# Transformer block with two attention kinds and a routed expert layer

A Trainium2 kernel in Tile, and a series of changes to it. Each change is traced through the code, then its result is given.

The kernel normalises 512 tokens, projects them with float32r high and low splits, runs differential and then stick-breaking attention, and ends with a 32-expert routed layer of 64 slots per expert. `Weave` interleaves projection bundles with attention tasks: each tick runs the delayed steps that are due and then one bundle. TensorE fills PSUM banks of the tags `mm`, `tr`, `sc` and `o`, ScalarE and VectorE evacuate them, GpSimd masks and takes powers, and most loads go out on sync. Expert weights pass through a ring of 16 slots, most of which reuse the buffers of the attention phase. Tile derives the waits from the tiles that each instruction reads and writes, and hands a slot on after the last access to its tile.

## The inputs

The reference program's inputs, by name, type and shape:

~~~text
x: float32 [1, 512, 1024]
g_attn: float32 [1, 1024]
w_in: float32 [1, 1024, 3072]
qn_g: float32 [1, 64]
kn_g: float32 [1, 64]
lam_q1: float32 [1, 64]
lam_k1: float32 [1, 64]
lam_q2: float32 [1, 64]
lam_k2: float32 [1, 64]
subln_g: float32 [1, 128]
sb_out_g: float32 [1, 64]
rel_bias: float32 [32, 4]
w_o: float32 [1, 1024, 1024]
g_ffn: float32 [1, 1024]
w_router_g: float32 [1, 1024, 4]
b_router_g: float32 [1, 4]
w_router_e: float32 [1, 1024, 32]
b_router_e: float32 [1, 32]
w1: float32 [1, 32, 1024, 512]
w3: float32 [1, 32, 1024, 512]
w2: float32 [1, 32, 512, 1024]
~~~

## The kernel

This version passes the check below. Parts that the changes do not touch are left out, as marked.

~~~python
from contextlib import ExitStack
import numpy as np
import concourse.bass as bass
import concourse.tile as tile
from concourse import mybir
from concourse._compat import with_exitstack
F32 = mybir.dt.float32
F32R = mybir.dt.float32r
BF16 = mybir.dt.bfloat16
I32 = mybir.dt.int32
U32 = mybir.dt.uint32
AF = mybir.ActivationFunctionType
ALU = mybir.AluOpType
AX = mybir.AxisListType
PSUM = bass.MemoryType.PSUM
DRAM = bass.MemoryType.DRAM
P = 128
SEQ = 512
D = 1024
NT = SEQ // P
KC = D // P
NE = 32
HID = 512
SLOTS = 64
EPS = 1e-6
BIG = 1e30
class Weave:
    def __init__(self):
        self.gens, self.due, self.tick = [], [], 0
    def add(self, gen):
        self.gens.append(gen)
    def later(self, n, fn):
        self.due.append((self.tick + n, fn))
    def chain(self, *stages):
        n = 0
        for d, fn in stages:
            n += d
            self.later(n, fn)
    def step(self):
        self.tick += 1
        now = sorted((d for d in self.due if d[0] <= self.tick), key=lambda d: d[0])
        self.due = [d for d in self.due if d[0] > self.tick]
        for _, fn in now:
            fn()
        while self.gens:
            try:
                next(self.gens[0])
                return True
            except StopIteration:
                self.gens.pop(0)
        return False
    def fill(self, n):
        for _ in range(n):
            self.step()
    def flush(self):
        while self.due:
            now, self.due = sorted(self.due, key=lambda d: d[0]), []
            for _, fn in now:
                fn()
@with_exitstack
def tile_block(ctx: ExitStack, tc: tile.TileContext, a: dict, out: bass.AP):
    nc = tc.nc
    const = ctx.enter_context(tc.tile_pool(name="const", bufs=1, side="left"))
    dram = ctx.enter_context(tc.tile_pool(name="dram", bufs=1, space=DRAM))
    psum = ctx.enter_context(tc.tile_pool(name="psum", bufs=2, space=PSUM))
    def bank(tag, shape=(P, 512), name=None):
        return psum.tile(list(shape), F32, tag=tag, name=name or f"ps_{tag}")
    pool_w8 = tc.alloc_tile_pool(name="w8", bufs=1, side="left", reuse_waits="tile")
    pool_q8 = tc.alloc_tile_pool(name="q8", bufs=1, side="left", reuse_waits="tile")
    pool_raw = tc.alloc_tile_pool(name="raw", bufs=1, side="left", reuse_waits="tile")
    pool_at = tc.alloc_tile_pool(name="at", bufs=1, side="left", reuse_waits="tile")
    pool_mx = tc.alloc_tile_pool(name="mx", bufs=1, side="right", reuse_waits="tile")
    mixh = pool_mx.tile([P, NT, KC, P], F32R, name="mixh")
    mixl = pool_mx.tile([P, NT, KC, P], F32R, name="mixl")
    pool_mx.seal()
    pool_ht = tc.alloc_tile_pool(name="ht", bufs=1, side="right", reuse_waits="tile")
# ... lines 77 to 81 left out
    def quad(tag, dt=F32R):
        return pool_q8.tile([P, 2, 2, SEQ], dt, tag=tag, name=tag, bufs=2)
# ... lines 84 to 91 left out
    COLS = {}
# ... lines 93 to 96 left out
    ORDER = [(g, n, j) for g in ("da", "sb") for j in range(2) for n in ("q", "k", "v")]
    N_IN = len(ORDER)
    KF = 6
    PIECES = [(i, w_in[:, k:k + 2, COLS[c]:COLS[c] + 256], k // 2) for i, c in enumerate(ORDER)
# ... lines 101 to 104 left out
    def load_w():
        if len(raw) < len(PIECES):
            i, src, n = PIECES[len(raw)]
            raw[i, n] = pool_raw.tile([P, 2, 256], F32, tag="w_raw", name="w_raw", bufs=4)
            nc.sync.dma_start(raw[i, n], src)
    def split_pieces(i, eng):
        wh = pool_w8.tile([P, 2048], F32R, tag="w_h", name="w_h", bufs=2)
        wl = pool_w8.tile([P, 2048], F32R, tag="w_l", name="w_l", bufs=2)
        if i == N_IN + 4:
            wh, wl = (w.rearrange("p (k c) -> p k c", k=2) for w in (wh, wl))
            part = lambda w, n: w[:, :, 256 * n:256 * n + 256]
        else:
            wh, wl = (w.rearrange("p (k c) -> p k c", c=256) for w in (wh, wl))
            part = lambda w, n: w[:, 2 * n:2 * n + 2]
        split[i] = (wh, wl)
        def high(n):
            nc.scalar.copy(part(wh, n), raw[i, n])
        def low(n):
            eng.tensor_tensor(part(wl, n), raw[i, n], part(wh, n).bitcast(F32), op=ALU.subtract)
            load_w()
        return [lambda f=f, n=n: f(n) for j, _, n in PIECES if j == i for f in (high, low)]
    nc.sync.dma_start(x_t[0], x_in[0])
    ga = a["g_attn"]
    nc.scalar.dma_start(g_all, bass.AP(tensor=ga.tensor, offset=ga.offset, ap=[[0, P], [1, D]]))
    gqk = const.tile([P, 2], F32, name="gqk")
    gsub = const.tile([P, 1], F32, name="gsub")
    gsb = const.tile([P, 1], F32, name="gsb")
    col = lambda ap, n: bass.AP(tensor=ap.tensor, offset=ap.offset, ap=[[1, n], [1, 1]])
    for m in range(2):
        rows = slice(64 * m, 64 * m + 64)
        nc.scalar.dma_start(gqk[rows, 0:1], col(a["qn_g"], 64))
        nc.scalar.dma_start(gqk[rows, 1:2], col(a["kn_g"], 64))
    load_w()
    load_w()
    nc.sync.dma_start(x_t[1], x_in[1])
    load_w()
    load_w()
    for t in range(2, NT):
        nc.sync.dma_start(x_t[t], x_in[t])
    ident = const.tile([P, P], F32, name="ident")
    ones_f = const.tile([P, P], F32, name="ones_f")
    nc.vector.memset(ones_f, 1.0)
    nc.gpsimd.affine_select(ident, ones_f, pattern=[[1, P]], compare_op=ALU.is_equal, fill=0.0,
                            base=0, channel_multiplier=-1)
    neg_half = const.tile([P, 8], F32, name="neg_half")
    nc.gpsimd.memset(neg_half, -0.5)
    def rstd_of(dst, ss, n, w):
        nc.vector.tensor_scalar(ss, ss, 1.0 / n, EPS, op0=ALU.mult, op1=ALU.add)
        nc.gpsimd.tensor_tensor(dst, ss, neg_half[:, :w], op=ALU.pow)
    hTh = pool_ht.tile([P, NT, KC, P], F32R, name="hTh")
    hTl = pool_ht.tile([P, NT, KC, P], F32R, name="hTl")
    sqs = [quad("kh", F32).rearrange("p a b c -> p a (b c)") for _ in range(2)]
    sqs = [sqs[t // 2][:, t % 2] for t in range(NT)]
    rs0 = const.tile([P, NT], F32, name="rs0")
    def square(t):
        ss = const.tile([P, 1], F32, tag="ss1", name="ss1", bufs=2)
        nc.scalar.activation(sqs[t], x_t[t], AF.Square, accum_out=ss)
        rstd_of(rs0[:, t:t + 1], ss, D, 1)
    def scale(t):
        for h in range(2):
            cs = slice(h * 512, h * 512 + 512)
            nc.vector.scalar_tensor_tensor(sqs[t][:, cs], x_t[t][:, cs], rs0[:, t:t + 1], g_all[:, cs],
                                           op0=ALU.mult, op1=ALU.mult)
    def turn_x(t, *between):
        for h in range(2):
            pb = bank("tr")
            for k in range(4):
                c = (4 * h + k) * P
                nc.tensor.transpose(pb[:, k * P:(k + 1) * P], sqs[t][:, c:c + P], ident)
            ph = pb.rearrange("p (k t) -> p k t", k=4)
            dh = hTh[:, t, 4 * h:4 * h + 4]
            nc.scalar.copy(dh, ph)
            for f in between[h:h + 1]:
                f()
            nc.vector.tensor_tensor(hTl[:, t, 4 * h:4 * h + 4], ph, dh.bitcast(F32),
                                    op=ALU.subtract)
    nc.gpsimd.tensor_scalar(gqk[:, 0:1], gqk[:, 0:1], -0.125, None, op0=ALU.mult)
    first = split_pieces(0, nc.gpsimd)
    high, low = first[0::2], first[1::2]
    square(0)
    high[0](), high[1](), low[0]()
    scale(0)
    square(1)
# ... lines 188 to 192 left out
    lamv = pool_at.tile([P, 4, 64], F32, name="lamv")
    rb = pool_at.tile([32, 4], F32, name="rb")
    bt = pool_q8.tile([P, 4, 512], F32, tag="bt", name="bt")
    vdram = dram.tile([4, P, 640], F32, name="vdram")
    def small_loads():
        nc.sync.dma_start(rb, a["rel_bias"])
        nc.sync.dma_start(oh_rel, a["rel_onehot"])
        for m in range(2):
            nc.sync.dma_start(gsb[64 * m:64 * m + 64], col(a["sb_out_g"], 64))
        nc.sync.dma_start(gsub, col(a["subln_g"], 128))
        for i, n in enumerate(("lam_q1", "lam_k1", "lam_q2", "lam_k2")):
            s = a[n]
            nc.sync.dma_start(lamv[:, i], bass.AP(tensor=s.tensor, offset=s.offset, ap=[[0, P], [1, 64]]))
    def bias_rows():
        nc.vector.tensor_scalar(gsub, gsub, 0.8, None, op0=ALU.mult)
# ... lines 208 to 212 left out
    def with_split(i, bundles, at=(5, 6, 7, 8, 9, 10, 11, 12)):
        todo = None
        for n, b in enumerate(bundles):
            if n == at[0]:
                todo = split_pieces(i + 1, nc.vector)
            if n in at and todo:
                todo.pop(0)()
            yield b
        for f in todo or []:
            f()
    def rows_bundles(lh, ll, w, t0, pb, order, first_k=True, last_k=True):
        wh, wl = w
        for u in range(2):
# ... lines 226 to 242 left out
    def halves(e):
        return slice(64 * e, 64 * e + 64), slice(64 - 64 * e, 128 - 64 * e)
    def put_q(qs, src, gain=None):
        g = [1.0 if gain is None else gain[halves(e)[0]] for e in range(2)]
        for e in range(2):
            hi, lo = halves(e)
            nc.scalar.activation(qs(hi, e), src(hi), AF.Copy, scale=g[e])
        def low():
            for e in range(2):
                hi, lo = halves(e)
                nc.vector.scalar_tensor_tensor(qs(lo, e), src(hi), g[e], qs(hi, e).bitcast(F32), op0=ALU.mult,
                                               op1=ALU.subtract)
        wv.chain((1, low))
    def put_k(kh, kl, src, gain=None):
        g = [1.0 if gain is None else gain[halves(e)[0]] for e in range(2)]
        for e in range(2):
            hi, lo = halves(e)
            nc.scalar.activation(kh(hi, e), src(hi), AF.Copy, scale=g[e])
        def low():
            for e in range(2):
                hi, lo = halves(e)
                nc.vector.scalar_tensor_tensor(kl(hi, e), src(hi), g[e], kh(hi, e).bitcast(F32), op0=ALU.mult,
                                               op1=ALU.subtract)
        def twin():
            for e in range(2):
                hi, lo = halves(e)
                nc.scalar.copy(kh(lo, e), kh(hi, e).bitcast(F32))
                nc.vector.tensor_copy(kl(lo, e), kl(hi, e).bitcast(F32))
        wv.chain((1, low), (1, twin))
    def make_v(i, res):
        v = pool_at.tile([P, NT, 256], F32, tag="v", name="v", bufs=2)
        res["v"] = v
        for t0 in (0, 2):
            pb = bank("mm", (P, 2, 256))
            yield from rows_bundles(hTh, hTl, split[i], t0, pb, range(KC))
            nc.scalar.copy(v[:, t0:t0 + 2], pb)
    def make_sb(i, n, res):
        if n == "q":
            res["q"] = quad("qs")
        else:
            res["k"] = quad("kh"), quad("kl")
        for c in range(2):
            pb = bank("mm")
            yield from cols_bundles(split[i], c, pb)
            src = lambda rows, pb=pb: pb[rows]
            if n == "q":
                put_q(lambda r, e, c=c: res["q"][r, e, c], src)
            else:
                put_k(lambda r, e, c=c: res["k"][0][r, e, c], lambda r, e, c=c: res["k"][1][r, e, c], src)
            yield
    def make_da(i, n, res):
        if n == "q":
            res["q"] = quad("qs")
        else:
            res["k"] = quad("kh"), quad("kl")
        for t0 in (0, 2):
            pb = bank("mm", (P, 2, 256))
            yield from rows_bundles(hTh, hTl, split[i], t0, pb, range(KC))
            flat = pb.rearrange("p u (g d) -> p (u g) d", d=64)
            sq = pool_at.tile([P, 8, 64], F32, tag="qn", name="qn", bufs=2)
            ss = const.tile([P, 8], F32, tag="ss8", name="ss8", bufs=2)
            rs = const.tile([P, 8], F32, tag="rs8", name="rs8", bufs=2)
            nc.scalar.activation(sq, flat, AF.Square)
            def total(ss=ss, sq=sq, rs=rs):
                nc.vector.reduce_sum(ss, sq, axis=AX.X)
                rstd_of(rs, ss, 64, 8)
            def norm(sq=sq, flat=flat, rs=rs):
                nc.vector.tensor_tensor(sq, flat, rs.unsqueeze(2).to_broadcast([P, 8, 64]), op=ALU.mult)
            def turn(t0=t0, sq=sq):
                sqf = sq.rearrange("p (u h g) d -> p u h (g d)", u=2, h=2)
                pt = bank("tr", (P, 2, 256))
                for h in range(2):
                    for u in range(2):
                        nc.tensor.transpose(pt[:, h, u * P:(u + 1) * P], sqf[:, u, h], ident)
                cs = slice(t0 * P, (t0 + 2) * P)
                src = lambda rows: pt[rows]
                if n == "q":
                    put_q(lambda r, e: res["q"][r, e, :, cs], src, gqk[:, 0:1])
                else:
                    put_k(lambda r, e: res["k"][0][r, e, :, cs], lambda r, e: res["k"][1][r, e, :, cs], src,
                          gqk[:, 1:2])
            wv.chain((1, total), (4, norm), (3, turn))
    def mix_out(*parts):
        for dh, dl, pb, gain in parts:
            nc.scalar.activation(dh, pb, AF.Copy, scale=gain)
        def low():
            for dh, dl, pb, gain in parts:
                nc.vector.scalar_tensor_tensor(dl, pb, gain, dh.bitcast(F32), op0=ALU.mult, op1=ALU.subtract)
        wv.chain((1, low))
    def scores(r, c, e, i):
        n = (i + 1) * P
        kh, kl = r["k"]
        q = r["q"][:, e, c, i * P:(i + 1) * P]
        pb = bank("sc")
        nc.tensor.matmul(pb[:, :n], lhsT=q, rhs=kl[:, e, c, :n], start=True, stop=False)
        nc.tensor.matmul(pb[:, :n], lhsT=q, rhs=kh[:, e, c, :n], start=False, stop=True)
        return pb
    def transposed(src, i, pool):
        n = (i + 1) * P
        pb = bank("tr")
        for j in range(i + 1):
            nc.tensor.transpose(pb[:, j * P:(j + 1) * P], src[:, j * P:(j + 1) * P], ident)
        dst = pool.tile([P, NT, P], F32, tag="pT", name="pT", bufs=3)
        nc.scalar.copy(dst[:, :i + 1], pb[:, :n].rearrange("p (j t) -> p j t", t=P))
        return dst
    def head_norm(o, src, sq, groups, width, after):
        ss = const.tile([P, 8], F32, tag="ho", name="ho", bufs=2)[:, :groups]
        rs = const.tile([P, 8], F32, tag="hr", name="hr", bufs=2)[:, :groups]
        nc.scalar.activation(sq, src, AF.Square)
        def total():
            nc.vector.reduce_sum(ss, sq, axis=AX.X)
            rstd_of(rs, ss, width, groups)
        def norm():
            nc.vector.tensor_tensor(o, src, rs.unsqueeze(2).to_broadcast([P, groups, width]), op=ALU.mult)
        wv.chain((1, total), (4, norm), (3, after))
    def sb_tasks(pool, j, r, rows):
        sigs, ats, pos = {}, {}, {}
        def weights(c, i, e):
            n = (i + 1) * P
            z = scores(r, c, e, i)
            sig, nsig = (pool.tile([P, SEQ + 1], F32, tag="p", name="p", bufs=8) for _ in range(2))
            nc.scalar.activation(nsig[:, :n], z[:, :n], AF.Sigmoid, scale=-0.125)
            nc.scalar.activation(sig[:, :n], z[:, :n], AF.Sigmoid, scale=0.125)
            nc.gpsimd.memset(nsig[:, n:n + 1], 1.0)
            nc.gpsimd.affine_select(nsig[:, i * P:n], nsig[:, i * P:n], pattern=[[-1, P]],
                                    compare_op=ALU.is_gt, fill=1.0, base=0, channel_multiplier=1)
            nc.gpsimd.affine_select(sig[:, i * P:n], sig[:, i * P:n], pattern=[[-1, P]],
                                    compare_op=ALU.is_gt, fill=0.0, base=0, channel_multiplier=1)
            rev = nsig[:, n::-1]
            nc.vector.tensor_tensor_scan(rev, rev, ones_f[:, 0:1].to_broadcast([P, n + 1]), 1.0,
                                         op0=ALU.mult, op1=ALU.mult)
            nc.gpsimd.tensor_tensor(sig[:, :n], sig[:, :n], nsig[:, 1:n + 1], op=ALU.mult)
            sigs[c, i, e] = sig
        def values(c, i, e):
            if (i, e) == (rows[c][0], 0):
                pos[c] = bank("o", (P, NT, 2, 64))
            at = ats.pop((c, i, e))
            for s in range(i + 1):
                for u in range(2):
                    nc.tensor.matmul(pos[c][64 * u:64 * u + 64, i, e], lhsT=at[:, s, 64 * u:64 * u + 64],
                                     rhs=r["v"][:, s, P * c + 64 * e:P * c + 64 * e + 64], start=(s == 0),
                                     stop=(s == i))
            if (i, e) == (rows[c][-1], 1):
                o = pool_at.tile([P, 8, 64], F32, tag="on", name="on", bufs=2)
                def turn():
                    pb = bank("tr")
                    for t in range(NT):
                        nc.tensor.transpose(pb[:, t * P:(t + 1) * P],
                                            o[:, 2 * t:2 * t + 2].rearrange("p e d -> p (e d)"), ident)
                    ck = 4 + 2 * j + c
                    mix_out((mixh[:, :, ck], mixl[:, :, ck], pb.rearrange("p (t q) -> p t q", q=P), gsb))
                head_norm(o, pos[c].rearrange("p t e d -> p (t e) d"), o, 8, 64, turn)
        def turn_w(c, i, e):
            ats[c, i, e] = transposed(sigs.pop((c, i, e)), i, pool)
        return [(weights, None, turn_w, values, (c, i, e)) for c in range(2) for i in rows[c] for e in range(2)]
    neg_lam = const.tile([P, 1], F32, name="neg_lam")
    def make_lambda():
        s2 = const.tile([P, 2], F32, name="lam_s")
        lp = const.tile([P, 64], F32, name="lam_p")
# ... lines 402 to 407 left out
    def da_tasks(pool, j, r):
        ps, ws, rcs, pos, outs = {}, {}, {}, {}, {}
        def weights(i, h):
            n = (i + 1) * P
            mn = const.tile([P, 2], F32, tag="mn", name="mn", bufs=4)
            sm = const.tile([P, 2], F32, tag="sm", name="sm", bufs=4)
            rc = const.tile([P, 2], F32, tag="rc", name="rc", bufs=4)
            cf = const.tile([P, 1], F32, tag="cf", name="cf", bufs=4)
            p = []
            for m in range(2):
                z = scores(r, h, m, i)
                e = pool.tile([P, SEQ + 1], F32, tag="p", name="p", bufs=8)
                nc.vector.tensor_tensor_reduce(e[:, :n], z[:, :n], bt[:, 2 * j + h, 384 - i * P:512],
                                               scale=1.0, scalar=3e38, op0=ALU.add, op1=ALU.min,
                                               accum_out=mn[:, m:m + 1])
                nc.scalar.activation(e[:, :n], e[:, :n], AF.Exp, bias=mn[:, m:m + 1], scale=-1.0,
                                     accum_out=sm[:, m:m + 1])
                p.append(e)
            ps[i, h] = (p, sm, rc, cf)
        def combine(i, h):
            n = (i + 1) * P
            p, sm, rc, cf = ps[i, h]
            nc.vector.reciprocal(rc, sm)
            nc.vector.scalar_tensor_tensor(cf, sm[:, 0:1], neg_lam, rc[:, 1:2], op0=ALU.mult, op1=ALU.mult)
            nc.vector.scalar_tensor_tensor(p[0][:, :n], p[1][:, :n], cf, p[0][:, :n], op0=ALU.mult,
                                           op1=ALU.add)
        def turn_w(i, h):
            ws[i, h] = transposed(ps[i, h][0][0], i, pool)
        def values(i, h):
            if i % 2 == 0 and h == 0:
                pos[i // 2] = bank("o", (P, 2, 2, P))
                outs[i // 2] = pool_at.tile([P, 2, 2, P], F32, tag="on", name="on", bufs=2)
            po, o = pos[i // 2][:, h, i % 2], outs[i // 2][:, h, i % 2]
            w = ws.pop((i, h))
            for s in range(i + 1):
                nc.tensor.matmul(po, lhsT=w[:, s], rhs=r["v"][:, s, h * P:(h + 1) * P],
                                 start=(s == 0), stop=(s == i))
            nc.scalar.activation(o, po, AF.Copy, scale=ps.pop((i, h))[2][:, 0:1])
            if i % 2 == 1 and h == 1:
                o4 = outs[i // 2].rearrange("p h u d -> p (h u) d")
                sq = pool.tile([P, 4, P], F32, tag="osq", name="osq", bufs=1)
                def turn():
                    pb = bank("tr", (P, 2, 2, P))
                    for hh in range(2):
                        for u in range(2):
                            nc.tensor.transpose(pb[:, hh, u], o4[:, 2 * hh + u], ident)
                    ts_ = slice(i - 1, i + 1)
                    mix_out(*((mixh[:, ts_, 2 * j + hh], mixl[:, ts_, 2 * j + hh], pb[:, hh], gsub)
                              for hh in range(2)))
                head_norm(o4, o4, sq, 4, P, turn)
        return [(weights, combine, turn_w, values, (i, h)) for i in range(NT) for h in range(2)]
    def attention(tasks, fills, lag):
        for n in range(len(tasks) + 4):
            for m in range(n):
                if m < len(tasks) and m + lag(m) == n:
                    tasks[m][2](*tasks[m][4])
            if n < len(tasks):
                tasks[n][0](*tasks[n][4])
            for m in range(n):
                if m < len(tasks) and m + lag(m) + 1 == n:
                    tasks[m][3](*tasks[m][4])
            k = fills(n)
            wv.fill(k // 2)
            if 0 <= n - 1 < len(tasks) and tasks[n - 1][1]:
                tasks[n - 1][1](*tasks[n - 1][4])
            wv.fill(k - k // 2)
    res = {(g, j): {} for g in ("sb", "da") for j in range(2)}
    for i, (g, n, j) in enumerate(ORDER):
        r = res[g, j]
        gen = make_v(i, r) if n == "v" else (make_sb(i, n, r) if g == "sb" else make_da(i, n, r))
        wv.add(with_split(i, gen))
    w1 = a["w1"][0].rearrange("e (h p r) f -> e h p (r f)", h=2, p=P)
    w3 = a["w3"][0].rearrange("e (h p r) f -> e h p (r f)", h=2, p=P)
    w2 = a["w2"][0].rearrange("e (h j p) d -> e h p j d", h=2, p=P)
    w2c = a["w2"][0].rearrange("e (j p) (c d) -> e c p j d", p=P, c=2)
    NP = NE // 2
    pools = {"w8": pool_w8, "q8": pool_q8}
    slots, ring = [("xs", "e0", 1), ("xs", "e1", 1), ("q8", "bt", 1)], [0]
    slots += [("q8", tag, 2) for tag in ("qs", "kl", "kh", "qs", "kl", "kh")]
    slots += [("n", f"n{i}", 1) for i in range(3)]
    slots += [("w8", tag, 2) for tag in ("w_h", "w_l", "w_h", "w_l")]
    def slot_tile(i):
        pool, tag, bufs = slots[i % len(slots)]
        return pools[pool].tile([P, 2048], F32, tag=tag, name=tag, bufs=bufs)
    def ring_tile():
        ring[0] += 1
        return slot_tile(ring[0] - 1)
    def load_parts(p):
        keys = [(n, h, e) for n in ("w1", "w3", "w2") for h in range(2) for e in range(2)]
        t = {}
        for n, h, e in keys:
            t[n, h, e] = ring_tile()
            if n != "w2":
                nc.sync.dma_start(t[n, h, e], (w1 if n == "w1" else w3)[2 * p + e, h])
            else:
                src = w2c if p == NP - 1 else w2
                nc.sync.dma_start(t[n, h, e].rearrange("p (j d) -> p j d", j=4 if p == NP - 1 else 2),
                                  src[2 * p + e, h])
            yield t
        yield t
    loads = load_parts(0)
    x_tile = []
    def open_x():
        pool_ht.release()
        pools["xs"] = tc.alloc_tile_pool(name="xs", bufs=1, side="right", reuse_waits="tile")
        xs = pools["xs"].tile([P, NT, D], F32, name="xs")
        for t in range(NT):
            nc.sync.dma_start(xs[:, t], x_in[t])
        x_tile.append(xs)
        next(loads), next(loads)
        pools["xs"].seal()
    def add_x(t0, nt, c0, pb):
        w = 512 // nt
        acc = x_tile[0][:, t0:t0 + nt, c0:c0 + w]
        nc.vector.tensor_tensor(acc, pb, acc, op=ALU.add)
    def out_first(c):
        if c == 0:
            open_x()
        for t0 in (0, 2):
            pb = bank("mm", (P, 2, 256))
            yield from rows_bundles(mixh, mixl, split[N_IN + c], t0, pb, range(KF))
            add_x(t0, 2, 256 * c, pb)
    for c in range(4):
        wv.add(with_split(N_IN + c, out_first(c), at=(2, 3, 4, 5, 6, 7, 8, 9)))
    pool_w = tc.alloc_tile_pool(name="pw", bufs=1, side="left", reuse_waits="tile")
    small_loads()
    wv.fill(2)
    turn_x(1)
    scale(2)
    square(3)
    wv.fill(4)
    turn_x(2)
    scale(3)
    wv.fill(4)
    turn_x(3)
    wv.fill(8)
    bias_rows()
    wv.fill(8)
    nc.sync.dma_start(bt, bass.AP(tensor=vdram.tensor, offset=vdram.offset + 127,
                                    ap=[[639, P], [640 * P, 4], [1, 512]]))
    wv.fill(20)
    nc.vector.memset(bt[0:64, :, 448:512], BIG)
    make_lambda()
    wv.fill(2)
    up, down = tuple(range(NT)), tuple(reversed(range(NT)))
    tasks = (da_tasks(pool_w, 0, res["da", 0]) + da_tasks(pool_w, 1, res["da", 1])
             + sb_tasks(pool_w, 0, res["sb", 0], (up, up)) + sb_tasks(pool_w, 1, res["sb", 1], (up, down)))
    attention(tasks, lambda n: 6 if n < 16 else 2 if n < 32 else 3 if n < 48 else 2, lambda n: 2 if n < 16 else 3)
    while wv.step():
        pass
    wv.flush()
    xs = x_tile[0]
    h2h = mixh.rearrange("p t (h r) q -> p t h (r q)", h=2)
    h2l = mixl.rearrange("p t (h r) q -> p t h (r q)", h=2)
    pool_w.release()
    pool_at.release()
    pool_r = tc.alloc_tile_pool(name="rt", bufs=1, side="left", reuse_waits="tile")
    pools["n"] = tc.alloc_tile_pool(name="experts", bufs=1, side="right", reuse_waits="tile")
    for tiles in loads:
        pass
    pools["n"].seal()
    gfp = pool_r.tile([P, 2, 4], F32, name="gfp")
    nc.sync.dma_start(gfp, a["g_ffn"][0].rearrange("(h p r) -> p h r", h=2, p=P))
    h2t = pool_r.tile([P, D], F32, name="h2t")
    gf_bc = h2t
    gf = a["g_ffn"]
    nc.sync.dma_start(gf_bc, bass.AP(tensor=gf.tensor, offset=gf.offset, ap=[[0, P], [1, D]]))
    wr = pool_r.tile([P, KC, 36], F32, name="wr")
    rbias = pool_r.tile([P, 36], F32, name="rbias")
    raw_r = {}
    for n, c0, w in (("w_router_g", 0, 4), ("w_router_e", 4, 32)):
        raw_r[n] = pool_r.tile([P, 2, 4 * w], F32, name=f"raw_{n}")
        nc.sync.dma_start(raw_r[n], a[n][0].rearrange("(h p r) c -> p h (r c)", h=2, p=P))
    for s, c0, n in ((a["b_router_g"], 0, 4), (a["b_router_e"], 4, 32)):
        nc.sync.dma_start(rbias[:, c0:c0 + n], bass.AP(tensor=s.tensor, offset=s.offset, ap=[[0, P], [1, n]]))
    gf_all = pool_r.tile([P, 2, 4, P], F32, name="gf_all")
    nc.gpsimd.tensor_copy(gf_all, gf_bc.rearrange("p (h b r) -> p h r b", h=2, r=4))
    for n, c0, w in (("w_router_g", 0, 4), ("w_router_e", 4, 32)):
        nc.vector.tensor_tensor(wr[:, :, c0:c0 + w], raw_r[n].rearrange("p h (r c) -> p (h r) c", r=4),
                                gfp.rearrange("p h r -> p (h r)").unsqueeze(2).to_broadcast([P, KC, w]),
                                op=ALU.mult)
    x2T = {}
    lg = pool_r.tile([P, NT, 36], F32, name="lg")
    ssq = pool_r.tile([P, NT, 2], F32, name="ssq")
    rstd2 = pool_r.tile([P, NT], F32, name="rstd2")
    sq2 = pool_r.tile([P, 512], F32, name="sq2")
    def half_done(t, h):
        xh = xs[:, t, h * 512:(h + 1) * 512]
        nc.scalar.activation(sq2, xh, AF.Square, accum_out=ssq[:, t, h:h + 1])
        pb = bank("tr")
# ... lines 598 to 600 left out
        x2T[2 * t + h] = pool_raw.tile([P, 4, P], F32, tag="w_raw", name="x2T", bufs=4)
        nc.scalar.copy(x2T[2 * t + h], pb.rearrange("p (k t) -> p k t", k=4))
    def norm_done(t):
        ss = const.tile([P, 1], F32, tag="ss1", name="ss1", bufs=2)
        nc.vector.tensor_tensor(ss, ssq[:, t, 0:1], ssq[:, t, 1:2], op=ALU.add)
        rstd_of(rstd2[:, t:t + 1], ss, D, 1)
    def logits(t):
        pl = bank("sc", (P, 36))
        for k in range(KC):
            nc.tensor.matmul(pl, lhsT=x2T[2 * t + k // 4][:, k % 4], rhs=wr[:, k], start=(k == 0), stop=(k == KC - 1))
        nc.vector.scalar_tensor_tensor(lg[:, t], pl, rstd2[:, t:t + 1], rbias, op0=ALU.mult, op1=ALU.add)
# ... lines 612 to 644 left out
    small = lambda shape, name, dt=F32: const.tile(list(shape), dt, name=name)
    tmp = lambda shape, name, dt=F32: pool_r.tile(list(shape), dt, name=name)
# ... lines 647 to 687 left out
    nc.vector.tensor_tensor(act, a12[:, 0], a12[:, 1], op=ALU.add)
    act_b = tmp([P, NT, NE], "act_b", BF16)
    nc.vector.tensor_copy(act_b, act)
    pr = bank("o", (P, NT + 1, NE))
    for t in range(NT):
        for s in range(t):
# ... lines 694 to 697 left out
    make_h2(NT - 1, nc.vector)
    rank = small([P, NT, NE], "rank")
    nc.vector.scalar_tensor_tensor(rank, pr[:, :NT], 1.0, act, op0=ALU.add, op1=ALU.mult)
    def wk(tag, shape, dt=F32, bufs=1):
        return work.tile(list(shape), dt, tag=tag, name=tag, bufs=bufs)
    def one_hot(rk):
        oh = wk("oh", [P, NT, 2, SLOTS], F32R)
        nc.vector.tensor_tensor(oh, rk.unsqueeze(3).to_broadcast([P, NT, 2, SLOTS]),
                                iota_s.unsqueeze(1).unsqueeze(1).to_broadcast([P, NT, 2, SLOTS]),
                                op=ALU.is_equal)
        return oh
    def dispatch(oh, gt):
        ohs = [oh[:, t].rearrange("p e s -> p (e s)") for t in range(NT)]
        d = {"xt": wk("xt", [P, KC, P])}
        for t in range(NT):
            nc.scalar.copy(turner[:, t, P:P + 4], gt[:, t])
        def gather():
            st = wk("st", [P, 2, 512])
            for h in range(2):
                pb = bank("tr")
                for t in range(NT):
                    nc.tensor.matmul(pb, lhsT=ohs[t], rhs=h2l[:, t, h], start=(t == 0), stop=False)
                    nc.tensor.matmul(pb, lhsT=ohs[t], rhs=h2h[:, t, h], start=False, stop=(t == NT - 1))
                    if t == NT - 1:
                        nc.scalar.copy(st[:, h], pb)
                    if t % 2 == 1:
                        yield
            for h in range(2):
                pb = bank("tr", (P, 4, P))
                for r in range(4):
                    nc.tensor.transpose(pb[:, r], st[:, h, r * P:(r + 1) * P], ident)
                nc.scalar.copy(d["xt"][:, 4 * h:4 * h + 4], pb)
                yield
        def finish():
            oht = wk("oht", [P, NT, P], F32R, bufs=2)
            gsl = const.tile([P, 1], F32, tag="gsl", name="gsl", bufs=2)
            g4 = const.tile([P, NT, 4], F32, tag="g4", name="g4", bufs=2)
            for u in range(2):
                pb = bank("tr", (P, 2, 256))
                for t in range(2):
                    nc.tensor.matmul(pb[:, t, :P + 4], lhsT=ohs[2 * u + t], rhs=turner[:, 2 * u + t], start=True,
                                     stop=True)
                nc.scalar.copy(oht[:, 2 * u:2 * u + 2], pb[:, :, :P])
                nc.vector.tensor_copy(g4[:, 2 * u:2 * u + 2], pb[:, :, P:P + 4])
            for e in range(2):
                rows = slice(64 * e, 64 * e + 64)
                nc.vector.reduce_sum(gsl[rows], g4[rows, :, 2 * e:2 * e + 2], axis=AX.XY)
            d["oht"], d["gsl"] = oht, gsl
        d["gather"], d["finish"] = gather, finish
        return d
    def hidden(t, d, fetch=None):
        xt = d["xt"]
        ph = {}
        for n in ("w1", "w3"):
            ph[n] = bank("mm")
            for h in range(2):
# ... lines 754 to 772 left out
    def put_y(yh, yl, py, gsl):
        nc.scalar.activation(yh, py, AF.Copy, scale=gsl)
        nc.vector.scalar_tensor_tensor(yl, py, gsl, yh.bitcast(F32), op0=ALU.mult, op1=ALU.subtract)
    def new_y():
        return wk("yh", [P, 2, 512], F32R), wk("yl", [P, 2, 512], F32R)
    def outputs(t, ht, gsl, fetch=None):
        py = [bank("sc") for _ in range(2)]
        for h in range(2):
# ... lines 781 to 792 left out
    def combine_half(y, oht, c, store=False):
        yh, yl = y
        for t_ in range(NT):
            pc = bank("o")
            nc.tensor.matmul(pc, lhsT=oht[:, t_], rhs=yl[:, c], start=True, stop=False)
            nc.tensor.matmul(pc, lhsT=oht[:, t_], rhs=yh[:, c], start=False, stop=True)
            acc = xs[:, t_, c * 512:(c + 1) * 512]
            nc.vector.tensor_tensor(acc, pc, acc, op=ALU.add)
            if store:
                nc.sync.dma_start(out[0, t_ * P:(t_ + 1) * P, c * 512:(c + 1) * 512], acc)
            yield
# ... lines 804 to 809 left out
    nc.scalar.activation(e2[:, :, 0], e2[:, :, 0], AF.Exp)
    nc.vector.scalar_tensor_tensor(den, e2[:, :, 0], 1.0, gs, op0=ALU.add, op1=ALU.mult)
    nc.vector.reciprocal(den, den)
    nc.vector.tensor_tensor(e2[:, :, 1], e2[:, :, 0], den, op=ALU.mult)
    nc.vector.tensor_tensor(a12[:, 0], a12[:, 0], den.unsqueeze(2).to_broadcast([P, NT, NE]), op=ALU.mult)
    nc.vector.tensor_tensor(a12[:, 1], a12[:, 1], e2[:, :, 1:2].to_broadcast([P, NT, NE]), op=ALU.mult)
    nc.vector.tensor_tensor(gate, a12[:, 0], a12[:, 1], op=ALU.add)
    cmax = tmp([P, 1], "cmax")
    nc.vector.reduce_max(cmax, pr[:, NT], axis=AX.X)
    cint = small([P, 1], "cint", I32)
    nc.vector.tensor_scalar(cint, cmax, -1.0, None, op0=ALU.add)
    nc.vector.tensor_scalar(cint, cint, 6, None, op0=ALU.arith_shift_right)
    gate_hl = small([P, NT, NE, 2], "gate_hl", F32R)
    nc.vector.tensor_copy(gate_hl[:, :, :, 0], gate)
    nc.vector.tensor_tensor(gate_hl[:, :, :, 1], gate, gate_hl[:, :, :, 0].bitcast(F32), op=ALU.subtract)
    turner = small([P, NT, P + 4], "turner", F32R)
    nc.vector.tensor_copy(turner[:, :, :P], ident.unsqueeze(1).to_broadcast([P, NT, P]))
    pool_r.release()
    pool_raw.release()
    work = tc.alloc_tile_pool(name="work", bufs=1, side="left", reuse_waits="tile")
    def overflow():
        turn = [0]
        spares = [i for i in range(len(slots) - 12) if slots[(ring[0] + i) % len(slots)][2] == 1]
        def spare():
            turn[0] += 1
            return slot_tile(ring[0] + spares[(turn[0] - 1) % len(spares)])
        with tc.If(rounds > 0):
            with tc.For_i(0, rounds, 1):
                nc.vector.tensor_scalar(rank, rank, -float(SLOTS), None, op0=ALU.add)
                with tc.For_i(0, NP, 1) as iv:
                    rk, gt = wk("ork", [P, NT, 2]), wk("ogt", [P, NT, 2, 2])
                    nc.vector.tensor_copy(rk, rank[:, :, bass.ds(iv * 2, 2)])
                    nc.vector.tensor_copy(gt, gate_hl[:, :, bass.ds(iv * 2, 2)].bitcast(F32))
                    dd = dispatch(one_hot(rk), gt.rearrange("p t e h -> p t (e h)"))
                    run(dd["gather"]())
                    dd["finish"]()
                    t = {}
                    def fetch(n, h, e):
                        t[n, h, e] = spare()
                        if n == "w2":
                            nc.sync.dma_start(t[n, h, e].rearrange("p (j d) -> p j d", j=2),
                                              w2[bass.ds(iv * 2 + e, 1), h].rearrange("o p j d -> p (o j) d"))
                        else:
                            src = w1 if n == "w1" else w3
                            nc.sync.dma_start(t[n, h, e],
                                              src[bass.ds(iv * 2 + e, 1), h].rearrange("o p f -> p (o f)"))
                    ht = turn_hidden(hidden(t, dd, fetch))
                    y = outputs(t, ht, dd["gsl"], fetch)
                    for c in range(2):
                        run(combine_half(y, dd["oht"], c))
    def run(*gens):
        gens = list(gens)
        while gens:
            for g in list(gens):
                try:
                    next(g)
                except StopIteration:
                    gens.remove(g)
    def pair_dispatch(p):
        oh = one_hot(rank[:, :, 2 * p:2 * p + 2])
        return dispatch(oh, gate_hl[:, :, 2 * p:2 * p + 2].bitcast(F32).rearrange("p t e h -> p t (e h)"))
# ... lines 871 to 875 left out
    for p in range(NP):
# ... lines 877 to 879 left out
        if last:
# ... lines 881 to 886 left out
            d["finish"]()
        else:
            for nxt in ahead if p == 0 else load_parts(p + 1):
                pass
        sl = hidden(tiles, d)
        nd = None if p >= NP - 2 else pair_dispatch(p + 1)
        g = nd["gather"]() if nd else iter(())
        run(*([combine_half(prev[0], prev[1], 0)] if prev else []), (next(g) for _ in range(4 if nd else 0)))
        ht = turn_hidden(sl)
        run(*([combine_half(prev[0], prev[1], 1)] if prev else []), g)
        if nd:
            nd["finish"]()
        if not last:
            prev = outputs(tiles, ht, d["gsl"]), d["oht"]
            tiles, d = nxt, nd
    yh, yl = new_y()
    for c in range(2):
        py = bank("sc")
        for j in range(4):
            for e in range(2):
                nc.tensor.matmul(py[64 * e:64 * e + 64], lhsT=ht[:, j, 64 * e:64 * e + 64],
                                 rhs=tiles["w2", c, e][:, j * 512:(j + 1) * 512], start=(j == 0), stop=(j == 3))
        put_y(yh[:, c], yl[:, c], py, d["gsl"])
        run(combine_half((yh, yl), d["oht"], c, store=True))
    pools["n"].release()
    pools["xs"].release()
    pool_mx.release()
    work.release()
    pool_q8.release()
    pool_w8.release()
_STARTS = [(-511, 15), (-90, 14), (-63, 13), (-45, 12), (-31, 11), (-22, 10), (-15, 9), (-11, 8),
           (-7, 7), (-6, 6), (-5, 5), (-4, 4), (-3, 3), (-2, 2), (-1, 1), (0, 0),
           (1, 17), (2, 18), (3, 19), (4, 20), (5, 21), (6, 22), (7, 23), (8, 24), (12, 25), (16, 26),
           (23, 27), (32, 28), (46, 29), (64, 30), (91, 31)]
def rel_onehot():
    rel = np.arange(-511, 129)
    oh = np.zeros((32, 640), np.float32)
    for i, (s, b) in enumerate(_STARTS):
        e = _STARTS[i + 1][0] if i + 1 < len(_STARTS) else 129
        oh[b, (rel >= s) & (rel < e)] = 1.0
    return oh
_INS = ['x', 'g_attn', 'w_in', 'qn_g', 'kn_g', 'lam_q1', 'lam_k1', 'lam_q2', 'lam_k2', 'subln_g',
        'sb_out_g', 'rel_bias', 'w_o', 'g_ffn', 'w_router_g', 'b_router_g', 'w_router_e', 'b_router_e',
        'w1', 'w3', 'w2']
def kernel(**inputs):
    import concourse.bacc as bacc
# ... lines 933 to 937 left out
    for n, v in data.items():
        arrays[f"in_{n}"] = v
        aps[n] = nc.dram_tensor(f"in_{n}", v.shape, mybir.dt.from_np(v.dtype), kind="ExternalInput").ap()
    out = nc.dram_tensor("out", (1, SEQ, D), F32, kind="ExternalOutput").ap()
# ... lines 942 to 946 left out
~~~

## The check

Each version is built for the chip and then run in the instruction-level simulator with its race detector on. The run must end, and the outputs must be finite and agree with the reference within bounds. A version can fail by a data race (a PSUM bank conflict among them), a semaphore race, a deadlock, NaN or inf, wrong values, a read of memory that it has not written, or a refusal by the build. The simulator fills memory that was never written with NaN and refuses most reads of bytes that still belong to an earlier tile. Tile gives a tile its slot at its first write; tiles of one tag take their slots in the order in which the code first writes them, while other ready work may be reordered; a deadlock over slots is found when the kernel is built.

## Change 1, to the kernel above

~~~diff
--- before.py
+++ after.py
@@ -552,7 +552,7 @@
     up, down = tuple(range(NT)), tuple(reversed(range(NT)))
     tasks = (da_tasks(pool_w, 0, res["da", 0]) + da_tasks(pool_w, 1, res["da", 1])
              + sb_tasks(pool_w, 0, res["sb", 0], (up, up)) + sb_tasks(pool_w, 1, res["sb", 1], (up, down)))
-    attention(tasks, lambda n: 6 if n < 16 else 2 if n < 32 else 3 if n < 48 else 2, lambda n: 2 if n < 16 else 3)
+    attention(tasks, lambda n: 6 if n < 16 else 2 if n < 32 else 3 if n < 48 else 2, lambda n: 3)
     while wv.step():
         pass
     wv.flush()
@@ -563,9 +563,6 @@
     pool_at.release()
     pool_r = tc.alloc_tile_pool(name="rt", bufs=1, side="left", reuse_waits="tile")
     pools["n"] = tc.alloc_tile_pool(name="experts", bufs=1, side="right", reuse_waits="tile")
-    for tiles in loads:
-        pass
-    pools["n"].seal()
     gfp = pool_r.tile([P, 2, 4], F32, name="gfp")
     nc.sync.dma_start(gfp, a["g_ffn"][0].rearrange("(h p r) -> p h r", h=2, p=P))
     h2t = pool_r.tile([P, D], F32, name="h2t")
@@ -580,6 +577,9 @@
         nc.sync.dma_start(raw_r[n], a[n][0].rearrange("(h p r) c -> p h (r c)", h=2, p=P))
     for s, c0, n in ((a["b_router_g"], 0, 4), (a["b_router_e"], 4, 32)):
         nc.sync.dma_start(rbias[:, c0:c0 + n], bass.AP(tensor=s.tensor, offset=s.offset, ap=[[0, P], [1, n]]))
+    for tiles in loads:
+        pass
+    pools["n"].seal()
     gf_all = pool_r.tile([P, 2, 4, P], F32, name="gf_all")
     nc.gpsimd.tensor_copy(gf_all, gf_bc.rearrange("p (h b r) -> p h r b", h=2, r=4))
     for n, c0, w in (("w_router_g", 0, 4), ("w_router_e", 4, 32)):
~~~

The change sets the attention lag to 3 for every task, including the first 16, and issues the remaining `load_parts(0)` loads and `pools["n"].seal()` after the router loads. Two things are to be checked: whether each `rc` and `v` slot is rewritten only after the delayed `values` has read it, and whether the moved loads get their slots with no cycle of waits on the sync queue.

With lag 3, `values` of task m runs at step m + 4. `rc` has four slots and is first written by `nc.vector.reciprocal(rc, sm)` in `combine`, at step m + 1. Task m + 4 takes the same slot at step m + 5, so its write follows the read. Tag `v` has two slots for four tiles. The sb tile of j = 0 replaces the one that da tasks 0 to 7 read up to step 11, and that of j = 1 replaces the one read in steps 12 to 19. Tile frees each slot after those matmuls, which take only `pT` tiles, `o` banks and the old `v`, so the new copy waits and then proceeds.

`open_x` sent two loads, so ten remain: `bt`, two each of `qs`, `kl` and `kh`, and `n0` to `n2`. The q8 tiles they replace are read by attention, earlier in the code, and the `n` tags have no earlier tile. The router loads now ahead of them fill new `pool_r` tiles, whose bytes wait for the released attention pools alone. All waits point backwards, so sync drains.

Verdict: it passes the check.

Result: the version passed the check.

## Change 2, to the kernel above

~~~diff
--- before.py
+++ after.py
@@ -552,7 +552,7 @@
     up, down = tuple(range(NT)), tuple(reversed(range(NT)))
     tasks = (da_tasks(pool_w, 0, res["da", 0]) + da_tasks(pool_w, 1, res["da", 1])
              + sb_tasks(pool_w, 0, res["sb", 0], (up, up)) + sb_tasks(pool_w, 1, res["sb", 1], (up, down)))
-    attention(tasks, lambda n: 6 if n < 16 else 2 if n < 32 else 3 if n < 48 else 2, lambda n: 2 if n < 16 else 3)
+    attention(tasks, lambda n: 6 if n < 16 else 2 + n % 2 if n < 48 else 2, lambda n: 2 if n < 32 else 3)
     while wv.step():
         pass
     wv.flush()
@@ -828,11 +828,11 @@
     pool_raw.release()
     work = tc.alloc_tile_pool(name="work", bufs=1, side="left", reuse_waits="tile")
     def overflow():
+        n = len(slots)
         turn = [0]
-        spares = [i for i in range(len(slots) - 12) if slots[(ring[0] + i) % len(slots)][2] == 1]
         def spare():
             turn[0] += 1
-            return slot_tile(ring[0] + spares[(turn[0] - 1) % len(spares)])
+            return slot_tile(ring[0] + (turn[0] - 1) % (n - 12))
         with tc.If(rounds > 0):
             with tc.For_i(0, rounds, 1):
                 nc.vector.tensor_scalar(rank, rank, -float(SLOTS), None, op0=ALU.add)
~~~

The change gives the first 32 tasks lag 2, alternates two and three fills from step 16 to 47, and lets `spare` cycle over the next `n - 12` ring slots whatever their `bufs`. Two things are to be checked: whether chunks 4 and 5 of `mixh` and `mixl` are written before `out_first` reads them, and whether every `spare` tile takes a buffer that no live expert tile holds.

Chunk 5 is finished by task 31: `values` at step 34, and `low` of `mix_out` 1 + 4 + 3 + 1 = 9 ticks later. By the printed fills this is tick 48 + 96 + 40 + 5 + 9 = 198, against 185 + 9 = 194 in the kernel above, while `out_first` keeps its tick. A chunk read too early would be a second fault, but it shows only in a run, after the build.

`slots` has 3 + 6 + 3 + 4 = 16 entries, so `spare` cycles over four. The block rewrites `rank`, which earlier dispatches read, so it belongs to the last pass, with 16 × 12 = 192 ring tiles taken and `ring[0] % 16` at 0. The spares are `e0`, `e1`, `bt` and `qs`. Twelve fetches make three `qs` tiles, and the tag has two slots.

Pair 15 holds entries 4 to 15, and entry 6 is `qs`, a `w1` half. One slot is free and the block, scheduled as a unit, needs two. The other is freed by `hidden(tiles, d)`, which stands behind the block and gets its `mm` banks only after those that the block's own `hidden` writes, so neither can start.

Verdict: it deadlocks.

Result: the version deadlocked.

~~~text
DeadlockException: Deadlock detected!
Tile qs_6542 (needed by I-6442, BassTileConditionalBlock from kernel.py::836) is waiting for a slot of tag 'qs' (without tag= or offset=, a tile's tag is its name) of pool 'q8' (bufs=2); only 1 of that tag's slots is held (by qs_6291), but this control-flow block can't start until as many are free as its body uses.
If the tiles on a line above must be live at the same time, raise bufs= for their tag or give some of them another tag.
  line 942, in kernel: with tile.TileContext(nc) as tc:
~~~

## Change 3, to the kernel above

~~~diff
--- before.py
+++ after.py
@@ -178,7 +178,6 @@
                 f()
             nc.vector.tensor_tensor(hTl[:, t, 4 * h:4 * h + 4], ph, dh.bitcast(F32),
                                     op=ALU.subtract)
-    nc.gpsimd.tensor_scalar(gqk[:, 0:1], gqk[:, 0:1], -0.125, None, op0=ALU.mult)
     first = split_pieces(0, nc.gpsimd)
     high, low = first[0::2], first[1::2]
     square(0)
@@ -321,7 +320,7 @@
                 else:
                     put_k(lambda r, e: res["k"][0][r, e, :, cs], lambda r, e: res["k"][1][r, e, :, cs], src,
                           gqk[:, 1:2])
-            wv.chain((1, total), (4, norm), (3, turn))
+            wv.chain((1, total), (4, norm), (7, turn))
     def mix_out(*parts):
         for dh, dl, pb, gain in parts:
             nc.scalar.activation(dh, pb, AF.Copy, scale=gain)
~~~

The change removes the GpSimd multiply of `gqk[:, 0:1]` by -0.125 and runs `turn` in `make_da` seven ticks after `norm` instead of three. Two things are to be checked: whether the q that `put_q` writes carries the scale and sign that the `Exp` in `da_tasks` expects, and whether each `qn` tile and each `qs`, `kh` and `kl` quad is complete before its readers.

`put_q` in `make_da` takes `gqk[:, 0:1]` as its gain, and the removed line is where -0.125 entered that column, so the gain is now plain `qn_g`. The rest of the path adds no such factor: `rstd_of(rs, ss, 64, 8)` scales to unit mean square, `scores` only multiplies matrices, and `tensor_tensor_reduce` has `scale=1.0`. `da_tasks` then takes the minimum of z plus `bt` and applies `AF.Exp` with `scale=-1.0` and that minimum as bias. With z = +q·k in place of -q·k/8, the exponent falls as the dot product grows, eight times too steeply. Keys that match best get the least weight.

`wv.chain` adds its delays, so `total`, `norm` and `turn` run 1, 5 and 12 ticks after the square, and `turn` still follows `norm`. Tag `qn` has two slots, and one passes on only after the transposes have read its tile. The quads are written four ticks later with the same contents, so the delay neither restores nor alters the factor. All da heads therefore give finite, wrong sums.

Verdict: it gives wrong values.

Result: the version gave wrong values.

~~~text
output 0 (1, 512, 1024): relative error 1.287e+00 (under 2e-2 is asked for); farthest at (0, 45, 737): -58.97612762451172 for 66.0806655883789
~~~

## Change 4, to the kernel above

~~~diff
--- before.py
+++ after.py
@@ -130,10 +130,6 @@
     gsub = const.tile([P, 1], F32, name="gsub")
     gsb = const.tile([P, 1], F32, name="gsb")
     col = lambda ap, n: bass.AP(tensor=ap.tensor, offset=ap.offset, ap=[[1, n], [1, 1]])
-    for m in range(2):
-        rows = slice(64 * m, 64 * m + 64)
-        nc.scalar.dma_start(gqk[rows, 0:1], col(a["qn_g"], 64))
-        nc.scalar.dma_start(gqk[rows, 1:2], col(a["kn_g"], 64))
     load_w()
     load_w()
     nc.sync.dma_start(x_t[1], x_in[1])
@@ -141,6 +137,10 @@
     load_w()
     for t in range(2, NT):
         nc.sync.dma_start(x_t[t], x_in[t])
+    for m in range(2):
+        rows = slice(64 * m, 64 * m + 64)
+        nc.sync.dma_start(gqk[rows, 0:1], col(a["qn_g"], 64))
+        nc.sync.dma_start(gqk[rows, 1:2], col(a["kn_g"], 64))
     ident = const.tile([P, P], F32, name="ident")
     ones_f = const.tile([P, P], F32, name="ones_f")
     nc.vector.memset(ones_f, 1.0)
~~~

The change moves the four `gqk` loads from the scalar queue to the sync queue, behind the `x_t` loads and the first four `load_w` calls. Two things are to be checked: whether the GpSimd multiply of `gqk[:, 0:1]` and every later reader wait for these loads, and whether no transfer ahead of them on sync waits for work that needs `gqk`.

The four loads fill both columns of `gqk` for partitions 0 to 63 and 64 to 127. The GpSimd multiply comes later in the code and reads column 0 on all partitions, so Tile makes it wait for both loads of that column. `put_q` reads the product, and `put_k` reads column 1 behind its own two loads. The Trainium skill, under "DMA: Bandwidth & Descriptors", says that the full semaphore count, and not the queue, shows that data has landed. That wait exists on sync as it did on scalar.

Ahead on sync stand four `x_t` loads and four `load_w` calls. Tag `w_raw` has four slots, so those four pieces take fresh ones, and the `x_t` loads only bring in `x_in`; none waits for compute. The fifth `load_w` is called inside `low`, behind the `gqk` loads, and waits for a GpSimd subtraction to free its slot. GpSimd's multiply waits for loads that stand ahead of that fifth piece. The waits run one way, and the gains arrive unchanged.

Verdict: it passes the check.

Result: the version passed the check.

## Change 5, to the kernel above

~~~diff
--- before.py
+++ after.py
@@ -709,8 +709,6 @@
     def dispatch(oh, gt):
         ohs = [oh[:, t].rearrange("p e s -> p (e s)") for t in range(NT)]
         d = {"xt": wk("xt", [P, KC, P])}
-        for t in range(NT):
-            nc.scalar.copy(turner[:, t, P:P + 4], gt[:, t])
         def gather():
             st = wk("st", [P, 2, 512])
             for h in range(2):
@@ -726,7 +724,8 @@
                 pb = bank("tr", (P, 4, P))
                 for r in range(4):
                     nc.tensor.transpose(pb[:, r], st[:, h, r * P:(r + 1) * P], ident)
-                nc.scalar.copy(d["xt"][:, 4 * h:4 * h + 4], pb)
+                nc.vector.tensor_tensor(d["xt"][:, 4 * h:4 * h + 4], pb,
+                                        gfp[:, h].unsqueeze(2).to_broadcast([P, 4, P]), op=ALU.mult)
                 yield
         def finish():
             oht = wk("oht", [P, NT, P], F32R, bufs=2)
~~~

The change removes the copies of `gt` into `turner[:, t, P:P + 4]` and makes `gather` multiply each transposed bank by `gfp` while writing `d["xt"]`. Two things are to be checked: whether `turner[:, :, P:P + 4]` holds the current pair's gates when `finish` reads it, and whether `gfp` still owns its bytes when `gather` reads it after `pool_r.release()`.

`turner` gets its first 128 columns from `nc.vector.tensor_copy(turner[:, :, :P], ...)`, and the removed copies were what put `gt` into columns P to P + 3. `finish` multiplies by all P + 4 columns, so it would read gates never written. That fault needs a run, and the build comes first.

`gfp` is the first tile of `pool_r`. After `pool_r.release()` and `pool_raw.release()`, `work` begins at the base of the raw pool, which is 4 × 2 = 8 KiB. Its tiles `oh` (2 KiB), `xt` (4) and `st` (4) put `st` across KiB 6 to 10, over the start of `pool_r`. With `reuse_waits="tile"`, the first `st` waits until `gfp` has had its last reader, a late pair's `gather`. That `gather` needs a later `st`, and the tag has one slot.

So pair 0 gets no `xt`, and `hidden` cannot read its `w1` tile in `e0`. Ring tile 16, the fifth load of pair 1, wraps to `e0`, whose single slot pair 0 still holds. That load can get no slot while `st` and `gfp` wait for each other.

Verdict: it deadlocks.

Result: the version deadlocked.

~~~text
DeadlockException: Deadlock detected!
Tile e0_3817 (needed by I-3818, InstDMACopy from kernel.py::501) is waiting for a slot of tag 'e0' (without tag= or offset=, a tile's tag is its name) of pool 'xs' (bufs=1); all of that tag's slots are held by e0_2731.
If the tiles on a line above must be live at the same time, raise bufs= for their tag or give some of them another tag.
  line 941, in kernel: with tile.TileContext(nc) as tc:
~~~
